# A change to a kernel

A Trainium2 kernel in Tile. Each change is traced through the code before it is run; then its result is given, and at the end why.

## The inputs

From the reference program:

~~~python
D_MODEL = 2048
BATCH = 1
SEQ = 256
DEPTH = 1
DIFF_WIDTH = D_MODEL // 2
SB_WIDTH = D_MODEL - DIFF_WIDTH
DIFF_QK_DIM = 64
DIFF_V_DIM = 2 * DIFF_QK_DIM
DIFF_HEADS = DIFF_WIDTH // DIFF_V_DIM
SB_HEAD_DIM = 128
SB_HEADS = SB_WIDTH // SB_HEAD_DIM
D_FF = 4 * D_MODEL
ROPE_THETA = 500000.0
ROPE_FRACTION_DEN = 4
BLOCK_Q = 128
NORM_EPS = 1e-6
NEG_INF = -1e30
PROJ_SPLITS = (
    2 * DIFF_HEADS * DIFF_QK_DIM,
    2 * DIFF_HEADS * DIFF_QK_DIM,
    DIFF_HEADS * DIFF_V_DIM,
    SB_HEADS * SB_HEAD_DIM,
    SB_HEADS * SB_HEAD_DIM,
    SB_HEADS * SB_HEAD_DIM,
)
PROJ_WIDTH = sum(PROJ_SPLITS)
kernel_name = "hymba_diff_stickbreaking_hybrid"
_first_inputs = setup_inputs
_narrow_inputs = setup_inputs
_drawn_inputs = setup_inputs
def setup_inputs(seed: int = 0) -> dict:
    key = jax.random.key(seed)
    ks = jax.random.split(key, 16)
    f32 = jnp.float32
    def normal(k, shape, scale):
        return jax.random.normal(k, shape, f32) * scale
    return {
        "x": normal(ks[0], (BATCH, SEQ, D_MODEL), 1.0),
        "ln1": 1.0 + normal(ks[1], (DEPTH, D_MODEL), 0.02),
        "w_in": normal(ks[2], (DEPTH, D_MODEL, PROJ_WIDTH), D_MODEL ** -0.5),
        "lambda_q1": normal(ks[3], (DEPTH, DIFF_QK_DIM), 0.1),
        "lambda_k1": normal(ks[4], (DEPTH, DIFF_QK_DIM), 0.1),
        "lambda_q2": normal(ks[5], (DEPTH, DIFF_QK_DIM), 0.1),
        "lambda_k2": normal(ks[6], (DEPTH, DIFF_QK_DIM), 0.1),
        "diff_head_norm": 1.0 + normal(ks[7], (DEPTH, DIFF_V_DIM), 0.02),
        "sb_head_norm": 1.0 + normal(ks[8], (DEPTH, SB_HEAD_DIM), 0.02),
        "w_out": normal(ks[9], (DEPTH, DIFF_WIDTH + SB_WIDTH, D_MODEL), (DIFF_WIDTH + SB_WIDTH) ** -0.5),
        "ln2": 1.0 + normal(ks[10], (DEPTH, D_MODEL), 0.02),
        "w_mlp_in": normal(ks[11], (DEPTH, D_MODEL, D_FF), D_MODEL ** -0.5),
        "w_mlp_out": normal(ks[12], (DEPTH, D_FF, D_MODEL), 0.2 * D_FF ** -0.5),
        "ln_f": 1.0 + normal(ks[13], (D_MODEL,), 0.02),
    }
def setup_inputs(seed=0):
    import zlib
    import numpy as np
    out = dict(_first_inputs(seed))
    spreads = {}
    factors = {'ln1': 2.785,
     'lambda_q1': 4.798,
     'lambda_k1': 3.482,
     'lambda_q2': 8.0,
     'diff_head_norm': 6.236,
     'sb_head_norm': 5.155,
     'ln2': 8.0,
     'ln_f': 2.775}
    for name, (base, spread) in spreads.items():
        noise = np.random.default_rng([zlib.crc32(name.encode()), seed]).standard_normal(out[name].shape)
        drawn = base * np.exp(spread * noise) if base else spread * noise
        out[name] = jnp.asarray(drawn.astype(out[name].dtype))
    for name, factor in factors.items():
        out[name] = (out[name] * factor).astype(out[name].dtype)
    return out
def setup_inputs(seed=0):
    out = dict(_narrow_inputs(seed))
    wider = {'lambda_q2': 12.0, 'diff_head_norm': 3.85, 'sb_head_norm': 3.8, 'ln_f': 3.12}
    for name, times in wider.items():
        mean = out[name].mean()
        out[name] = (mean + times * (out[name] - mean)).astype(out[name].dtype)
    return out
def setup_inputs(seed=0):
    import zlib
    import numpy as np
    out = dict(_drawn_inputs(seed))
    spreads = {}
    factors = {'lambda_q2': 6.33}
    for name, (base, spread) in spreads.items():
        noise = np.random.default_rng([zlib.crc32(name.encode()), seed]).standard_normal(out[name].shape)
        drawn = base * np.exp(spread * noise) if base else spread * noise
        out[name] = jnp.asarray(drawn.astype(out[name].dtype))
    for name, factor in factors.items():
        out[name] = (out[name] * factor).astype(out[name].dtype)
    return out
~~~

## The kernel

This version passes the check below.

~~~python
import math
from collections import deque
from contextlib import ExitStack
import concourse.bass as bass
import concourse.tile as tile
from concourse import mybir
from concourse.masks import make_identity
from concourse._compat import with_exitstack
F32 = mybir.dt.float32
F32R = mybir.dt.float32r
BF16 = mybir.dt.bfloat16
AF = mybir.ActivationFunctionType
ALU = mybir.AluOpType
AX = mybir.AxisListType
PSUM = bass.MemoryType.PSUM
P = 128
S = 256
D = 2048
DFF = 4 * D
NT = S // P
KT = D // P
NB = 512
CK = 4
HK = 2
HG = 4
EPS = 1e-6
TINY = 1e-36
NEG = -1e30
BIG = 2.0 ** 95
FMAX = 3.4028235e38
LN_IN = 2.0 ** -32
LN_OUT = -16.0 * math.log(2.0)
LAM_INIT = 0.8 - 0.6 * math.exp(-0.3 * 0)
W_BUFS = 3
S_BUFS = 4
START_ORDER = "x0 c0 x1 c1 m0 x2 c2 m1 c3 x3 m2 x4 c4 m3 c5 x5 m4 x6 c6 m5 c7 x7 m6"
WARM0, WARM1 = 5, 4
AHEAD = 3
@with_exitstack
def tile_hybrid_layer(
    ctx: ExitStack,
    tc: tile.TileContext,
    x: bass.AP,
    ln1: bass.AP,
    w_in: bass.AP,
    lambda_q1: bass.AP,
    lambda_k1: bass.AP,
    lambda_q2: bass.AP,
    lambda_k2: bass.AP,
    diff_head_norm: bass.AP,
    sb_head_norm: bass.AP,
    w_out: bass.AP,
    ln2: bass.AP,
    w_mlp_in: bass.AP,
    w_mlp_out: bass.AP,
    ln_f: bass.AP,
    rope: bass.AP,
    out: bass.AP,
):
    nc = tc.nc
    nc.scalar.preload_act_table_set("natural_log_exp_and_others")
    cpool = ctx.enter_context(tc.tile_pool(name="cpool", bufs=1))
    wpool = ctx.enter_context(tc.tile_pool(name="wpool", bufs=W_BUFS))
    spool = ctx.enter_context(tc.tile_pool(name="spool", bufs=S_BUFS))
    apool = ctx.enter_context(tc.tile_pool(name="apool", bufs=16))
    tiny = ctx.enter_context(tc.tile_pool(name="tiny", bufs=4))
    x_v = x[0].rearrange("(t p) c -> p t c", p=P)
    xt = [cpool.tile([P, NT, NB], F32, tag=f"x{nb}", name=f"x{nb}") for nb in range(4)]
    rows1 = cpool.tile([KT, P], F32, name="rows1")
    rows2 = cpool.tile([KT + 2, P], F32, name="rows2")
    lamv = cpool.tile([P, 4, 64], F32, name="lamv")
    rope_t = cpool.tile([P, NT, 2, 16], F32, name="rope_t")
    def small_loads():
        nc.sync.dma_start(rows2[0:KT, :], ln2[0].rearrange("(k p) -> k p", p=P))
        nc.sync.dma_start(rows2[KT:KT + 1, :], diff_head_norm)
        nc.sync.dma_start(rows2[KT + 1:KT + 2, :], sb_head_norm)
        nc.sync.dma_start(rope_t, rope)
        for i, l in enumerate((lambda_q1, lambda_k1, lambda_q2, lambda_k2)):
            nc.sync.dma_start(lamv[:, i, :], l[0].partition_broadcast(P))
    idle = cpool.tile([P, NB], BF16, name="idle")
    nc.vector.memset(idle, 0.0)
    ident = cpool.tile([P, P], F32, name="ident")
    make_identity(nc, ident)
    one_c = cpool.tile([P, 1], F32, name="one_c")
    nc.vector.memset(one_c, 1.0)
    eps_c = cpool.tile([P, 1], F32, name="eps_c")
    nc.vector.memset(eps_c, EPS * LN_IN)
    lnout_c = cpool.tile([P, 1], F32, name="lnout_c")
    nc.vector.memset(lnout_c, LN_OUT)
    three_c = cpool.tile([P, 1], F32, name="three_c")
    nc.vector.memset(three_c, 3.0)
    dmask = cpool.tile([P, 2 * P], F32, name="dmask")
    smask = cpool.tile([P, 2 * P], F32, name="smask")
    nc.gpsimd.memset(dmask, 0.0)
    nc.gpsimd.memset(smask, 0.0)
    for seg in (0, 1):
        for mask, base in ((dmask, 0), (smask, -1)):
            sl = mask[:, seg * P:(seg + 1) * P]
            nc.gpsimd.affine_select(out=sl, in_=sl, compare_op=ALU.is_ge, fill=NEG,
                                    base=base, pattern=[[-1, P]], channel_multiplier=1)
    def rsqrt_mean(ss, n, width, name, r, eps=EPS, most=FMAX):
        v = tiny.tile([P, n], F32, tag=f"v{n}", name=f"v_{name}")
        nc.vector.tensor_scalar(v, ss, 1.0 / width, eps, op0=ALU.mult, op1=ALU.add)
        nc.vector.tensor_scalar(v, v, TINY, BIG, op0=ALU.max, op1=ALU.min)
        lv = tiny.tile([P, n], F32, tag=f"lv{n}", name=f"lv_{name}")
        nc.scalar.activation(lv, v, AF.Ln, scale=LN_IN)
        r0 = tiny.tile([P, n], F32, tag=f"r0{n}", name=f"r0_{name}")
        nc.scalar.activation(r0, lv, AF.Exp, scale=-0.5, bias=lnout_c)
        a = tiny.tile([P, n], F32, tag=f"a{n}", name=f"a_{name}")
        nc.vector.scalar_tensor_tensor(a, v, -0.5, r0, op0=ALU.mult, op1=ALU.mult)
        nc.vector.tensor_tensor(a, a, r0, op=ALU.mult)
        nc.vector.scalar_tensor_tensor(a, a, 1.5, r0, op0=ALU.add, op1=ALU.mult)
        nc.vector.scalar_tensor_tensor(r, ss, most, a, op0=ALU.is_le, op1=ALU.mult)
    def split_pair(dst, ps, g, per_kt):
        if per_kt:
            for j in range(HK):
                nc.scalar.activation(dst[:, j, 0, :], ps[:, j * S:(j + 1) * S], AF.Copy, scale=g[:, j:j + 1])
            for j in range(HK):
                nc.vector.scalar_tensor_tensor(dst[:, j, 1, :], ps[:, j * S:(j + 1) * S], g[:, j:j + 1],
                                               dst[:, j, 0, :].bitcast(F32),
                                               op0=ALU.mult, op1=ALU.subtract)
        else:
            pv = ps.rearrange("p (k s) -> p k s", k=HK)
            nc.scalar.activation(dst[:, :, 0, :], pv, AF.Copy, scale=g)
            nc.vector.scalar_tensor_tensor(dst[:, :, 1, :], pv, g,
                                           dst[:, :, 0, :].bitcast(F32),
                                           op0=ALU.mult, op1=ALU.subtract)
    jobs = []
    chunks = []
    def add_chunk(view, products, after=None, pools=None):
        c = len(chunks)
        chunks.append(view)
        nh = CK // HK
        for h in range(nh):
            jobs.append((c, h, products, after if h == nh - 1 else None, pools))
    wt = {}
    sp = {}
    mlp = {"n": 0}
    state = {"dma": 0, "conv": 0, "job": 0, "ahead": AHEAD}
    def issue_dma():
        c = state["dma"]
        if c < len(chunks):
            pool = mlp["w"] if "w" in mlp and c % 2 else wpool
            t = pool.tile([P, CK, NB], F32, tag="w", name=f"w{c}")
            if c == 0:
                for h in range(2):
                    cs = slice(h * S, (h + 1) * S)
                    nc.sync.dma_start(xt[0][:, :, cs], x_v[:, :, cs])
                    if h == 0:
                        nc.sync.dma_start(rows1, ln1[0].rearrange("(k p) -> k p", p=P))
                    nc.sync.dma_start(t[:, h * HK:(h + 1) * HK, :], chunks[0][:, h * HK:(h + 1) * HK, :])
            else:
                if c < len(xt):
                    nc.sync.dma_start(xt[c], x_v[:, :, c * NB:(c + 1) * NB])
                step = HK if c == 1 else CK
                for k in range(0, CK, step):
                    ks = slice(k, k + step)
                    nc.sync.dma_start(t[:, ks, :], chunks[c][:, ks, :])
            if c == 3:
                small_loads()
            wt[c] = t
            state["dma"] += 1
    def issue_conv():
        i = state["conv"]
        if i >= len(jobs):
            return
        c, h, _, _, pools = jobs[i]
        state["conv"] += 1
        if c is None:
            return
        w = wt[c][:, h * HK:(h + 1) * HK, :]
        pool = mlp["split"] if "split" in mlp and i % 3 == 2 else spool
        ph, pl = pools or ((pool, "wh"), (pool, "wl"))
        wh = ph[0].tile([P, HK, NB], F32R, tag=ph[1], name=f"wh{i}")
        for j in (range(HK) if i == 0 else (slice(0, HK),)):
            state["wh"] = nc.scalar.copy(wh[:, j], w[:, j])
        wl = pl[0].tile([P, HK, NB], F32R, tag=pl[1], name=f"wl{i}")
        for j in (range(HK) if i == 0 else (slice(0, HK),)):
            state["wl"] = nc.vector.tensor_tensor(wl[:, j], w[:, j], wh[:, j].bitcast(F32), op=ALU.subtract)
        sp[i] = (wh, wl)
        if h == CK // HK - 1:
            del wt[c]
            issue_dma()
    side = deque()
    hooks = {}
    def tick(n=2):
        for task in list(side)[:n]:
            try:
                next(task)
            except StopIteration:
                side.remove(task)
    def run_jobs(upto, nside=3):
        while state["job"] < upto:
            i = state["job"]
            if i in hooks:
                hooks[i]()
            while state["conv"] < min(i + 1 + state["ahead"], len(jobs)):
                issue_conv()
            c, h, products, after, _ = jobs[i]
            products(h, *sp.pop(i, (None, None)))
            if after is not None:
                after()
            tick(nside)
            if n_proj <= i < n_out0:
                tick(nside)
            state["job"] += 1
    def products_acc(get_acc, act, k0, first, last):
        def f(h, wh, wl):
            acc = get_acc()
            for j in range(HK):
                kt = k0 + h * HK + j
                a = act(kt)
                for t in range(NT):
                    st = slice(t * P, (t + 1) * P)
                    s0 = first and h == 0 and j == 0
                    s1 = last and h == CK // HK - 1 and j == HK - 1
                    nc.tensor.matmul(acc[t], a[:, 0, st], wh[:, j, :], start=s0, stop=False)
                    nc.tensor.matmul(acc[t], a[:, 0, st], wl[:, j, :], start=False, stop=False)
                    state["mm"] = nc.tensor.matmul(acc[t], a[:, 1, st], wh[:, j, :], start=False, stop=s1)
        return f
    xs = [None] * (KT // HK)
    mixT = [None] * (KT // HK)
    def act_xs(kt):
        return xs[kt // HK][:, kt % HK]
    def act_mix(kt):
        while mixT[kt // HK] is None:
            tick()
        return mixT[kt // HK][:, kt % HK]
    ps_acc = ctx.enter_context(tc.tile_pool(name="ps_acc", bufs=4, space=PSUM))
    ps_tp = ctx.enter_context(tc.tile_pool(name="ps_tp", bufs=1, space=PSUM))
    attn = ExitStack()
    ap_ = attn.enter_context(tc.tile_pool(name="attn", bufs=2))
    ps_sc = attn.enter_context(tc.tile_pool(name="ps_sc", bufs=1, space=PSUM))
    ps_o = attn.enter_context(tc.tile_pool(name="ps_o", bufs=1, space=PSUM))
    def norm_columns(rows, n, name):
        gps = ps_sc.tile([P, n], F32, tag="sc", name=f"ps_{name}")
        nc.tensor.transpose(gps, rows, ident[:n, :n])
        g = cpool.tile([P, n], F32, name=name)
        nc.vector.tensor_copy(g, gps)
        return g
    gT = {}
    def keep_clock_up(n, name):
        warm = ps_acc.tile([P, NB], F32, tag="acc", name=f"warm_{name}")
        for _ in range(n):
            nc.tensor.matmul(warm, idle[:, :P], idle, start=True, stop=True)
    ghd = cpool.tile([P, 1], F32, name="ghd")
    lamc = cpool.tile([P, 2], F32, name="lamc")
    epsc = cpool.tile([P, 1], F32, name="epsc")
    mostc = cpool.tile([P, 1], F32, name="mostc")
    ss1 = cpool.tile([P, NT, 4], F32, name="ss1")
    rstd1 = cpool.tile([P, NT], F32, name="rstd1")
    rstd_dq = cpool.tile([P, NT], F32, name="rstd_dq")
    rstd_sq = cpool.tile([P, NT], F32, name="rstd_sq")
    def sumsq(dst, src, name):
        junk = cpool.tile([P, NB], F32, tag="junk", name=f"junk_{name}")
        nc.scalar.activation(junk, src, AF.Square, accum_out=dst)
    def x_pair(p2):
        if p2 == 0:
            gT[1] = norm_columns(rows1, KT, "g1T")
        pool, tag = ((ps_tp, "tp"), (ps_o, "o"))[p2 % 2]
        tp = pool.tile([P, HK * S], F32, tag=tag, name=f"xtp{p2}")
        for j in range(HK):
            kt = p2 * HK + j
            for t in range(NT):
                nc.tensor.transpose(tp[:, j * S + t * P:j * S + (t + 1) * P],
                                    xt[kt // 4][:, t, (kt % 4) * P:(kt % 4 + 1) * P], ident)
        if p2 == 0:
            keep_clock_up(WARM1, "b")
        xs[p2] = apool.tile([P, HK, 2, S], F32R, tag="act", name=f"xs{p2}")
        split_pair(xs[p2], tp, gT[1][:, p2 * HK:(p2 + 1) * HK], True)
    def x_norm():
        for nb in range(4):
            for t in range(NT):
                sumsq(ss1[:, t, nb:nb + 1], xt[nb][:, t, :], f"x{nb}{t}")
        ss1t = tiny.tile([P, NT], F32, tag="sst", name="ss1t")
        nc.vector.tensor_reduce(ss1t, ss1, axis=AX.X, op=ALU.add)
        rsqrt_mean(ss1t, NT, D, "rstd1", rstd1)
        nc.vector.tensor_scalar_mul(rstd_dq, rstd1, 64.0 ** -0.5)
        nc.vector.tensor_scalar_mul(rstd_sq, rstd1, 128.0 ** -0.5)
    def parameters():
        g = norm_columns(rows2, KT + 2, "g2T")
        gT[2] = g
        nc.vector.tensor_scalar_mul(ghd, g[:, KT:KT + 1], 1.0 - LAM_INIT)
        lamp = cpool.tile([P, 2, 64], F32, name="lamp")
        nc.vector.tensor_tensor(lamp, lamv[:, 0::2, :], lamv[:, 1::2, :], op=ALU.mult)
        lams = cpool.tile([P, 2], F32, name="lams")
        nc.vector.tensor_reduce(lams, lamp, axis=AX.X, op=ALU.add)
        lame = cpool.tile([P, 2], F32, name="lame")
        nc.scalar.activation(lame, lams, AF.Exp)
        neglam = cpool.tile([P, 1], F32, name="neglam")
        nc.vector.scalar_tensor_tensor(neglam, lame[:, 1:2], -LAM_INIT, lame[:, 0:1],
                                       op0=ALU.add, op1=ALU.subtract)
        size = cpool.tile([P, 1], F32, name="lamsize")
        nc.vector.scalar_tensor_tensor(size, neglam, -1.0, neglam, op0=ALU.mult, op1=ALU.max)
        nc.vector.tensor_scalar_max(size, size, 1.0)
        c = lamc[:, 0:1]
        nc.vector.reciprocal(c, size)
        nc.vector.tensor_tensor(lamc[:, 1:2], neglam, c, op=ALU.mult)
        nc.vector.scalar_tensor_tensor(epsc, c, EPS, c, op0=ALU.mult, op1=ALU.mult)
        nc.vector.scalar_tensor_tensor(mostc, c, FMAX, c, op0=ALU.mult, op1=ALU.mult)
    def x_norm_parameters():
        with ExitStack() as st:
            st.enter_context(tc.issue_after(state["wh"].ins))
            st.enter_context(tc.issue_after(state["wl"].ins))
            st.enter_context(tc.issue_after(state["mm"].ins))
            x_norm()
            parameters()
    hooks[KT // HK - 1] = x_norm_parameters
    def turn(dst, bl, src, engines):
        for t in range(NT):
            nc.vector.transpose(bl[:, t].rearrange("p f (k b) -> p f k b", b=32),
                                src[t].rearrange("p (k f a) -> p f k a", k=4, f=4))
        dv = dst.rearrange("p (t i) k b -> p t i (k b)", t=NT)
        for i in range(4):
            for f in range(4):
                engines[(i * 4 + f) % len(engines)].dma_start(
                    dv[f * 32:(f + 1) * 32, :, i, :], bl[i * 32:(i + 1) * 32, :, f, :])
    grp = {}
    def prep_task(kind):
        src = grp[kind, "src"]
        if kind[0] == "d":
            rotary(src, ap_.tile([P, 2, NT, 8, 16], F32, tag="bl", name=f"bl_{kind}", bufs=1))
        yield
        dst = ap_.tile([P, HG, S], F32, tag="qkT", name=f"T_{kind}", bufs=4)
        dv = dst.rearrange("p k (t i b) -> p t i k b", t=NT, i=4)
        sv = src.rearrange("p t (k f a) -> p t f k a", k=HG, f=4)
        for i in range(4):
            for f in range(4):
                nc.vector.transpose(dv[f * 32:(f + 1) * 32, :, i], sv[i * 32:(i + 1) * 32, :, f])
            yield
        grp[kind] = dst
    def rotary(src, scratch):
        v = src.rearrange("p t (g c) -> p t g c", c=64)
        cs = rope_t[:, :, 0:1, :]
        sn = rope_t[:, :, 1:2, :]
        ro, rs = scratch[:, 0], scratch[:, 1]
        for t in range(NT):
            nc.vector.tensor_tensor(ro[:, t, :, 0:8], v[:, t, :, 8:16],
                                    sn[:, t, :, 0:8].broadcast_to([P, 8, 8]), op=ALU.mult)
            nc.vector.tensor_tensor(ro[:, t, :, 8:16], v[:, t, :, 0:8],
                                    sn[:, t, :, 8:16].broadcast_to([P, 8, 8]), op=ALU.mult)
            nc.vector.tensor_tensor(rs[:, t], v[:, t, :, 0:16],
                                    cs[:, t].broadcast_to([P, 8, 16]), op=ALU.mult)
            nc.vector.tensor_tensor(v[:, t, :, 0:16], ro[:, t], rs[:, t], op=ALU.add)
    def finish_pair(o, g, kt2, name, **norm):
        ov = o.rearrange("p (g c) -> p g c", c=P)
        sq = ap_.tile([P, 4, P], F32, tag="sq", name=f"sq_{name}", bufs=1)
        nc.scalar.activation(sq, ov, AF.Square)
        ss = tiny.tile([P, 4], F32, tag="hss", name=f"hss_{name}")
        nc.vector.tensor_reduce(ss, sq, axis=AX.X, op=ALU.add)
        r = tiny.tile([P, 4], F32, tag="hr", name=f"hr_{name}")
        rsqrt_mean(ss, 4, P, name, r, **norm)
        on = ap_.tile([P, 4, P], F32, tag="on", name=f"on_{name}", bufs=1)
        nc.vector.tensor_tensor(on, ov, r.unsqueeze(2).broadcast_to([P, 4, P]), op=ALU.mult)
        yield
        tp = ps_tp.tile([P, 2 * S], F32, tag="tp", name=f"mtp_{name}")
        for i in range(4):
            nc.tensor.transpose(tp[:, i * P:(i + 1) * P], on[:, i, :], ident)
        yield
        mixT[kt2] = apool.tile([P, HK, 2, S], F32R, tag="act", name=f"mixT{kt2}")
        split_pair(mixT[kt2], tp, g, False)
    def diff_task(gi):
        while f"dk{gi}" not in grp:
            yield
        qT, kT = grp[f"dq{gi}"], grp[f"dk{gi}"]
        wTs = {}
        done = 0
        def values(h):
            v = grp[f"dv{gi}", "src"]
            nm, wT = wTs.pop(h)
            if h % 2 == 0:
                wTs["o"] = ps_o.tile([P, 512], F32, tag="o", name=f"o_{nm}")
            o = wTs["o"]
            pv_products(o, h, [wT[:, S:S + P]], [wT[:, 0:P], wT[:, P:S]], v)
            if h % 2 == 1:
                yield
                yield from finish_pair(o, ghd, (gi * HG + h) // 2, nm, eps=epsc, most=mostc)
        for h in range(HG):
            nm = f"d{gi}{h}"
            sc = ps_sc.tile([P, 2, 512], F32, tag="sc", name=f"sc_{nm}")
            for cs, qs, ks, last in ((slice(0, S), slice(P, S), slice(0, S), False),
                                     (slice(S, S + P), slice(0, P), slice(0, P), True)):
                for m in range(2):
                    dm = slice(m * 64, (m + 1) * 64)
                    nc.tensor.matmul(sc[:, m, cs], qT[dm, h, qs], kT[dm, h, ks],
                                     start=not last, stop=last, skip_group_check=True)
            yield
            nc.vector.tensor_tensor(sc[:, :, P:3 * P], sc[:, :, P:3 * P],
                                    dmask.unsqueeze(1).broadcast_to([P, 2, 2 * P]), op=ALU.add)
            nm4 = tiny.tile([P, 2, 2], F32, tag="nmax", name=f"nmax_{nm}")
            nc.vector.tensor_reduce(nm4[:, 1, :], sc[:, :, 0:S], axis=AX.X, op=ALU.max, negate=True)
            nc.vector.tensor_reduce(nm4[:, 0, :], sc[:, :, S:S + P], axis=AX.X, op=ALU.max, negate=True)
            e = ap_.tile([P, 2, 3 * P], F32, tag="e", name=f"e_{nm}", bufs=2)
            es = tiny.tile([P, 2, 2], F32, tag="es", name=f"es_{nm}")
            segs = {1: slice(0, S), 0: slice(S, S + P)}
            for qt in (1, 0):
                for m in range(2):
                    nc.scalar.activation(e[:, m, segs[qt]], sc[:, m, segs[qt]], AF.Exp,
                                         bias=nm4[:, qt, m:m + 1],
                                         accum_out=es[:, qt, m:m + 1])
            er = tiny.tile([P, 2, 2], F32, tag="er", name=f"er_{nm}")
            nc.vector.reciprocal(er, es)
            nc.vector.tensor_tensor(er, er, lamc.unsqueeze(1).broadcast_to([P, 2, 2]), op=ALU.mult)
            w = e[:, 0, :]
            for qt in (1, 0):
                s = segs[qt]
                nc.vector.tensor_scalar_mul(e[:, 1, s], e[:, 1, s], er[:, qt, 1:2])
                nc.vector.scalar_tensor_tensor(w[:, s], w[:, s], er[:, qt, 0:1], e[:, 1, s],
                                               op0=ALU.mult, op1=ALU.add)
            yield
            tp = ps_tp.tile([P, 2 * S], F32, tag="tp", name=f"wtp_{nm}")
            for i in range(3):
                nc.tensor.transpose(tp[:, i * P:(i + 1) * P], w[:, i * P:(i + 1) * P], ident)
            wT = ap_.tile([P, 3 * P], F32, tag="wT", name=f"wT_{nm}", bufs=4)
            nc.scalar.copy(wT, tp[:, :3 * P])
            wTs[h] = (nm, wT)
            yield
            if (f"dv{gi}", "src") in grp:
                yield from values(done)
                done += 1
        while (f"dv{gi}", "src") not in grp:
            yield
        while done < HG:
            yield from values(done)
            done += 1
    def pv_products(o, h, lhs0, lhs1, v):
        for qt, lhs in ((0, lhs0), (1, lhs1)):
            c0 = ((h % 2) * 2 + qt) * P
            for kb, l in enumerate(lhs):
                nc.tensor.matmul(o[:, c0:c0 + P], l, v[:, kb, h * P:(h + 1) * P],
                                 start=kb == 0, stop=kb == len(lhs) - 1)
    def sb_task(gi):
        while f"sk{gi}" not in grp:
            yield
        qT, kT = grp[f"sq{gi}"], grp[f"sk{gi}"]
        for hp in range(HG // 2):
            nm = f"s{gi}{hp}"
            sc = ps_sc.tile([P, 2, 512], F32, tag="sc", name=f"sc_{nm}")
            for hh in range(2):
                h = hp * 2 + hh
                nc.tensor.matmul(sc[:, hh, 0:S], qT[:, h, P:S], kT[:, h, 0:S],
                                 start=True, stop=False, skip_group_check=True)
                nc.tensor.matmul(sc[:, hh, S:S + P], qT[:, h, 0:P], kT[:, h, 0:P],
                                 start=False, stop=True, skip_group_check=True)
            yield
            nc.vector.tensor_tensor(sc[:, :, P:3 * P], sc[:, :, P:3 * P],
                                    smask.unsqueeze(1).broadcast_to([P, 2, 2 * P]), op=ALU.add)
            z = sc[:, :, :3 * P]
            t = ap_.tile([P, 2, 3 * P], F32, tag="e", name=f"t_{nm}", bufs=2)
            nc.scalar.activation(t, z, AF.Abs)
            nc.scalar.activation(t, t, AF.Exp, scale=-1.0)
            nc.scalar.activation(t, t, AF.Ln, bias=one_c)
            u = ap_.tile([P, 2, 3 * P], F32, tag="th", name=f"u_{nm}", bufs=1)
            nc.scalar.activation(u, z, AF.Relu)
            yield
            a = ap_.tile([P, 2, 3 * P], F32, tag="tl", name=f"a_{nm}", bufs=1)
            for hh in range(2):
                for s in (slice(0, S), slice(S, S + P)):
                    nc.vector.tensor_tensor_scan(a[:, hh, s][:, ::-1], u[:, hh, s][:, ::-1], t[:, hh, s][:, ::-1],
                                                 0.0, op0=ALU.add, op1=ALU.add)
            nc.vector.tensor_tensor(a, z, a, op=ALU.subtract)
            nc.scalar.activation(a, a, AF.Exp)
            yield
            while (f"sv{gi}", "src") not in grp:
                yield
            v = grp[f"sv{gi}", "src"]
            o = ps_o.tile([P, 512], F32, tag="o", name=f"o_{nm}")
            aT2 = ap_.tile([P, 2, 3 * P], F32, tag="th", name=f"aT_{nm}", bufs=1)
            for hh in range(2):
                tp = ps_tp.tile([P, 2 * S], F32, tag="tp", name=f"atp_{nm}{hh}")
                for i in range(3):
                    nc.tensor.transpose(tp[:, i * P:(i + 1) * P], a[:, hh, i * P:(i + 1) * P], ident)
                aT = aT2[:, hh, :]
                nc.scalar.copy(aT, tp[:, :3 * P])
                yield
                pv_products(o, hp * 2 + hh, [aT[:, S:S + P]], [aT[:, 0:P], aT[:, P:S]], v)
            yield
            yield from finish_pair(o, gT[2][:, KT + 1:KT + 2], KT // HK // 2 + (gi * HG + hp * 2) // 2, nm)
    cols = {"dq": 0, "dk": 1024, "dv": 2048, "sq": 3072, "sk": 4096, "sv": 5120}
    order = "dq0 dk0 dv0 sq0 sk0 sv0 dq1 dk1 sq1 sk1 sv1 dv1".split()
    def proj_block(kind):
        c0 = cols[kind[:2]] + int(kind[2]) * NB
        acc = {}
        def get_acc():
            if not acc:
                for t in range(NT):
                    acc[t] = ps_acc.tile([P, NB], F32, tag="acc", name=f"acc_{kind}{t}")
            return acc
        def after():
            isv = kind[1] == "v"
            dst = ap_.tile([P, NT, NB], F32, tag="v" if isv else "qk", name=f"src_{kind}",
                           bufs=2)
            sc_ = {"dq": rstd_dq, "sq": rstd_sq}.get(kind[:2], rstd1)
            for t in range(NT):
                nc.scalar.activation(dst[:, t, :], acc[t], AF.Copy, scale=sc_[:, t:t + 1])
            grp[kind, "src"] = dst
            if not isv:
                side.append(prep_task(kind))
            if kind[:2] == "dk":
                side.append(diff_task(int(kind[2])))
            if kind[:2] == "sk":
                side.append(sb_task(int(kind[2])))
        for c in range(KT // CK):
            view = w_in[0, c * CK * P:(c + 1) * CK * P, c0:c0 + NB].rearrange("(k p) n -> p k n", p=P)
            add_chunk(view, products_acc(get_acc, act_xs, c * CK, c == 0, c == KT // CK - 1),
                      after if c == KT // CK - 1 else None)
    for kind in order:
        proj_block(kind)
    n_proj = len(jobs)
    oacc = {}
    def get_oacc(nb):
        def f():
            if nb not in oacc:
                oacc[nb] = [ps_acc.tile([P, NB], F32, tag="acc", name=f"oacc{nb}{t}") for t in range(NT)]
            return oacc[nb]
        return f
    ss2 = cpool.tile([P, NT, 4], F32, name="ss2")
    xs2 = [None] * (KT // HK)
    def x2_task(nb):
        x2T = mlp["sb"].tile([P, NT * 4, 4, 32], F32, tag="hT", name=f"x2T{nb}", bufs=1)
        bl = mlp["sb"].tile([P, NT, 4, 4 * 32], F32, tag="bl", name=f"x2bl{nb}", bufs=1)
        turn(x2T, bl, [xt[nb][:, t, :] for t in range(NT)], [nc.sync, nc.gpsimd])
        yield
        yield
        for p2 in range(nb * 2, nb * 2 + 2):
            xs2[p2] = apool.tile([P, HK, 2, S], F32R, tag="act", name=f"xs2_{p2}")
            hi = [xs2[p2][:, j, 0, :].rearrange("p (i b) -> p i b", b=32) for j in range(HK)]
            lo = [xs2[p2][:, j, 1, :].rearrange("p (i b) -> p i b", b=32) for j in range(HK)]
            for j in range(HK):
                k, g = p2 % 2 * HK + j, gT[2][:, p2 * HK + j:p2 * HK + j + 1]
                nc.scalar.activation(hi[j], x2T[:, :, k, :], AF.Copy, scale=g)
            for j in range(HK):
                k, g = p2 % 2 * HK + j, gT[2][:, p2 * HK + j:p2 * HK + j + 1]
                nc.vector.scalar_tensor_tensor(lo[j], x2T[:, :, k, :], g, hi[j].bitcast(F32),
                                               op0=ALU.mult, op1=ALU.subtract)
            yield
    def oafter(nb):
        def f():
            for t in range(NT):
                nc.vector.tensor_tensor(xt[nb][:, t, :], xt[nb][:, t, :], oacc[nb][t], op=ALU.add)
            side.append(x2_task(nb))
            for t in range(NT):
                sumsq(ss2[:, t, nb:nb + 1], xt[nb][:, t, :], f"x2{nb}{t}")
        return f
    def out_chunk(nb, c, first, last):
        view = w_out[0, c * CK * P:(c + 1) * CK * P, nb * NB:(nb + 1) * NB].rearrange("(k p) n -> p k n", p=P)
        add_chunk(view, products_acc(get_oacc(nb), act_mix, c * CK, first, last),
                  oafter(nb) if last else None)
    ready = (0, 2, 3, 1)
    for c0, c1 in ((0, 2), (2, 3), (3, 4)):
        for nb in (0, 1):
            for i in range(c0, c1):
                out_chunk(nb, ready[i], i == 0, i == len(ready) - 1)
        if c1 == 3:
            n_out0 = len(jobs)
    for nb in (2, 3):
        for c in range(KT // CK):
            out_chunk(nb, c, c == 0, c == KT // CK - 1)
    n_out = len(jobs)
    def act_xs2(kt):
        while xs2[kt // HK] is None:
            tick()
        return xs2[kt // HK][:, kt % HK]
    def bank(name):
        i = mlp["n"] % 7
        mlp["n"] += 1
        pool = mlp["ps"] if i < 3 else ps_acc
        return pool.tile([P, NB], F32, tag="acc", name=name)
    FQ = 4
    FG = DFF // FQ // NB
    aT = {}
    ss3 = cpool.tile([P, NT, 5], F32, name="ss3")
    rs2 = {}
    def in_group(q, g):
        f0 = (q * FG + g) * NB
        acc = {}
        def get_acc():
            if not acc:
                for t in range(NT):
                    acc[t] = bank(f"ia{q}{g}{t}")
            return acc
        def turn_task():
            hT = mlp["sb"].tile([P, NT * 4, 4, 32], F32, tag="hT", name=f"hT{q}{g}", bufs=1)
            bl = mlp["sb"].tile([P, NT, 4, 4 * 32], F32, tag="bl", name=f"bl{q}{g}", bufs=1)
            turn(hT, bl, [acc[t] for t in range(NT)], [nc.sync, nc.gpsimd])
            yield
            nc.vector.scalar_tensor_tensor(hT, hT, 0.0, hT, op0=ALU.max, op1=ALU.mult)
            for kk in range(2):
                pair = apool.tile([P, HK, 2, S], F32R, tag="act", name=f"aT{q}{g}{kk}")
                s = hT[:, :, kk * 2:kk * 2 + 2, :].rearrange("p i k b -> p k i b")
                hi = pair[:, :, 0, :].rearrange("p k (i b) -> p k i b", b=32)
                lo = pair[:, :, 1, :].rearrange("p k (i b) -> p k i b", b=32)
                nc.scalar.copy(hi, s)
                nc.vector.tensor_tensor(lo, s, hi.bitcast(F32), op=ALU.subtract)
                aT[q, g * 2 + kk] = pair
                yield
        def after():
            side.append(turn_task())
            tick(1)
        for c in range(KT // CK):
            view = w_mlp_in[0, c * CK * P:(c + 1) * CK * P, f0:f0 + NB].rearrange("(k p) n -> p k n", p=P)
            add_chunk(view, products_acc(get_acc, act_xs2, c * CK, c == 0, c == KT // CK - 1),
                      after if c == KT // CK - 1 else None)
    def out_group(q, nb):
        acc = {}
        def get_acc():
            if not acc:
                for t in range(NT):
                    acc[t] = bank(f"ma{q}{nb}{t}")
            return acc
        def act(kt):
            while (q, kt // 2) not in aT:
                tick()
            return aT[q, kt // 2][:, kt % 2]
        def after():
            for t in range(NT):
                residual(nb, t, acc[t], slice(0, NB))
                if q == FQ - 1:
                    square_sum(nb, t, slice(0, NB), nb)
                    nc.vector.tensor_tensor(xt[nb][:, t, :], xt[nb][:, t, :],
                                            lnf_t[:, nb * NB:(nb + 1) * NB], op=ALU.mult)
        r0 = q * (DFF // FQ)
        views = [w_mlp_out[0, r0 + c * CK * P:r0 + (c + 1) * CK * P,
                           nb * NB:(nb + 1) * NB].rearrange("(k p) n -> p k n", p=P)
                 for c in range(KT // CK)]
        if (q, nb) != (FQ - 1, 3):
            for c in range(KT // CK):
                add_chunk(views[c], products_acc(get_acc, act, c * CK, c == 0, c == KT // CK - 1),
                          after if c == KT // CK - 1 else None)
            return
        kept = {}
        half = NB // 2
        def passes(o, t, cs, kt, w):
            a = act(kt)
            wh, wl = w
            st = slice(t * P, (t + 1) * P)
            j = kt % HK
            nc.tensor.matmul(o, a[:, 0, st], wh[:, j, cs], start=kt == 0, stop=False)
            nc.tensor.matmul(o, a[:, 0, st], wl[:, j, cs], start=False, stop=False)
            nc.tensor.matmul(o, a[:, 1, st], wh[:, j, cs], start=False, stop=kt == KT - 1)
        def first_token_tile(c):
            def f(h, wh, wl):
                kept[c * (CK // HK) + h] = (wh, wl)
                for j in range(HK):
                    passes(get_acc()[0], 0, slice(0, NB), c * CK + h * HK + j, (wh, wl))
            return f
        def first_done():
            residual(nb, 0, acc[0], slice(0, NB))
            base = square_base(0, nb)
            square_sum(nb, 0, slice(0, NB), nb)
            finish_tokens(0, base)
        def second_token_tile(hc):
            def f(h, wh, wl):
                o = acc[1] if hc == 0 else bank("ma_last")
                cs = slice(hc * half, (hc + 1) * half)
                for kt in range(KT):
                    passes(o[:, :half], 1, cs, kt, kept[kt // HK])
                residual(nb, 1, o[:, :half], cs)
                if hc == 1:
                    base = square_base(1, nb + 1)
                square_sum(nb, 1, cs, nb + hc)
                if hc == 1:
                    finish_tokens(1, base)
            return f
        act_tag = (apool, "act")
        for c in range(KT // CK):
            add_chunk(views[c], first_token_tile(c), first_done if c == KT // CK - 1 else None,
                      (act_tag, act_tag) if c < 2 else None)
        for hc in range(2):
            jobs.append((None, 0, second_token_tile(hc), None, None))
    def residual(nb, t, acc, cs):
        y = xt[nb][:, t, cs]
        nc.vector.scalar_tensor_tensor(y, acc, rs2["r"][:, t:t + 1], y, op0=ALU.mult, op1=ALU.add)
    def square_sum(nb, t, cs, i):
        y = xt[nb][:, t, cs]
        junk = cpool.tile([P, NB], F32, tag="junk", name=f"junk3{nb}{t}{i}")
        nc.scalar.activation(junk[:, cs], y, AF.Square, accum_out=ss3[:, t, i:i + 1])
    def square_base(t, n):
        b = tiny.tile([P, 1], F32, tag="sqb", name=f"sqb{t}")
        nc.vector.tensor_reduce(b, ss3[:, t, 0:n], axis=AX.X, op=ALU.add)
        return b
    def finish_tokens(t, base):
        last = ss3[:, t, 3 + t:4 + t]
        vm = tiny.tile([P, 1], F32, tag="fvm", name=f"fvm{t}")
        nc.vector.tensor_scalar(vm, last, base, BIG, op0=ALU.add, op1=ALU.min)
        lv = tiny.tile([P, 1], F32, tag="flv", name=f"flv{t}")
        nc.scalar.activation(lv, vm, AF.Ln, bias=eps_c, scale=LN_IN / D)
        r0 = tiny.tile([P, 1], F32, tag="fr0", name=f"fr0{t}")
        nc.scalar.activation(r0, lv, AF.Exp, scale=-0.5, bias=lnout_c)
        v = tiny.tile([P, 1], F32, tag="fv", name=f"fv{t}")
        nc.vector.tensor_scalar(v, vm, 1.0 / D, EPS, op0=ALU.mult, op1=ALU.add)
        ok = tiny.tile([P, 1], F32, tag="fok", name=f"fok{t}")
        nc.vector.tensor_scalar(ok, last, base, FMAX, op0=ALU.add, op1=ALU.is_le)
        nc.vector.tensor_scalar_mul(ok, ok, -0.5)
        a = tiny.tile([P, 1], F32, tag="fa", name=f"fa{t}")
        nc.vector.tensor_tensor(a, v, r0, op=ALU.mult)
        nc.vector.scalar_tensor_tensor(a, a, r0, three_c, op0=ALU.mult, op1=ALU.subtract)
        rf = cpool.tile([P, 1], F32, tag=f"rf{t}", name=f"rf{t}")
        nc.vector.scalar_tensor_tensor(rf, a, r0, ok, op0=ALU.mult, op1=ALU.mult)
        o_v = out[0, t * P:(t + 1) * P, :]
        h = NB // 2
        pieces = [(nc.vector, 0, 0, h), (nc.scalar, 1, 0, NB), (nc.vector, 0, h, NB), (nc.vector, 2, 0, NB),
                  (nc.vector, 3, 0, NB)]
        for eng, nb, c0, c1 in pieces:
            y = xt[nb][:, t, c0:c1]
            cs = slice(nb * NB + c0, nb * NB + c1)
            if nb == 3:
                nc.vector.scalar_tensor_tensor(y, y, rf, lnf_t[:, cs], op0=ALU.mult, op1=ALU.mult)
            elif eng is nc.scalar:
                nc.scalar.activation(y, y, AF.Copy, scale=rf)
            else:
                nc.vector.tensor_scalar_mul(y, y, rf)
            (nc.scalar if eng is nc.scalar else nc.sync).dma_start(o_v[:, cs], y)
    for q in range(FQ):
        for g in range(FG):
            in_group(q, g)
        for nb in range(4):
            out_group(q, nb)
    for _ in range(W_BUFS):
        issue_dma()
    with tc.manual_schedule(engines={mybir.EngineType.PE, mybir.EngineType.Activation, mybir.EngineType.DVE}):
        state["ahead"] = 0
        keep_clock_up(WARM0, "a")
        for step in START_ORDER.split():
            {"x": x_pair, "c": lambda i: issue_conv(), "m": lambda i: run_jobs(i + 1)}[step[0]](int(step[1]))
    state["ahead"] = AHEAD
    run_jobs(n_out0)
    while any(m is None for m in mixT):
        tick()
    attn.close()
    mlp["sb"] = ctx.enter_context(tc.tile_pool(name="mlp_sb", bufs=3))
    mlp["ps"] = ctx.enter_context(tc.tile_pool(name="mlp_ps", bufs=3, space=PSUM))
    lnf_t = mlp["sb"].tile([P, D], F32, tag="lnf", name="lnf_t", bufs=1)
    nc.sync.dma_start(lnf_t, ln_f.partition_broadcast(P))
    mlp["w"] = ctx.enter_context(tc.tile_pool(name="mlp_w", bufs=W_BUFS))
    gap = ctx.enter_context(tc.tile_pool(name="mlp_gap", bufs=1))
    gap.tile([P, 352], F32, name="mlp_gap")
    mlp["split"] = ctx.enter_context(tc.tile_pool(name="mlp_split", bufs=2))
    for _ in range(W_BUFS):
        issue_dma()
    state["ahead"] = AHEAD + 2
    run_jobs(n_out)
    ss2t = cpool.tile([P, NT], F32, name="ss2t")
    nc.vector.tensor_reduce(ss2t, ss2, axis=AX.X, op=ALU.add)
    rr2 = cpool.tile([P, NT], F32, name="rr2")
    nc.vector.tensor_scalar(rr2, ss2t, 1.0 / D, EPS, op0=ALU.mult, op1=ALU.add)
    nc.vector.reciprocal(rr2, rr2)
    rs2["r"] = rr2
    run_jobs(len(jobs))
def _rope_table():
    import numpy as np
    inv = np.float32(500000.0) ** (-np.arange(0, 16, 2, dtype=np.float32) / np.float32(16))
    ang = np.arange(S, dtype=np.float32)[:, None] * inv.astype(np.float32)[None, :]
    c, s = np.cos(ang.astype(np.float64)), np.sin(ang.astype(np.float64))
    t = np.stack([np.concatenate([c, c], 1), np.concatenate([-s, s], 1)], 1).astype(np.float32)
    return np.ascontiguousarray(t.reshape(NT, P, 2, 16).transpose(1, 0, 2, 3))
_INS = ['x', 'ln1', 'w_in', 'lambda_q1', 'lambda_k1', 'lambda_q2', 'lambda_k2', 'diff_head_norm',
        'sb_head_norm', 'w_out', 'ln2', 'w_mlp_in', 'w_mlp_out', 'ln_f']
_OUTS = [((1, 256, 2048), 'float32')]
def kernel(**inputs):
    import numpy as _np
    import concourse.bacc as _bacc
    import concourse.tile as _tile
    from concourse import mybir as _mybir
    from concourse.bass_utils import run_bass_kernel_spmd as _run
    nc = _bacc.Bacc("TRN2", target_bir_lowering=False, num_devices=1)
    arrays, args = {}, []
    tensors = [(name, inputs[name]) for name in _INS] + [("rope", _rope_table())]
    for name, a in tensors:
        a = _np.ascontiguousarray(a)
        arrays[f"in_{name}_dram"] = a
        args.append(nc.dram_tensor(f"in_{name}_dram", a.shape, _mybir.dt.from_np(a.dtype), kind="ExternalInput").ap())
    for i, (shape, dtype) in enumerate(_OUTS):
        dt = _mybir.dt.from_np(_np.dtype(dtype))
        args.append(nc.dram_tensor(f"out_{i}_dram", shape, dt, kind="ExternalOutput").ap())
    with _tile.TileContext(nc, schedule_with_timeline_sim=True) as tc:
        tile_hybrid_layer(tc, *args)
    r = _run(nc, [arrays], core_ids=[0])
    got = tuple(r.results[0][f"out_{i}_dram"] for i in range(len(_OUTS)))
    return got[0]
~~~

## The check

Each version is built for the chip and then run in the instruction-level simulator with its race detector on. The run must end, and the outputs must be finite and agree with the reference within bounds. A version can fail by a data race, a semaphore race, a deadlock, NaN or inf, wrong values, a read of memory that it has not written, or a refusal by the build. The simulator fills memory that was never written with NaN and refuses most reads of bytes that still belong to an earlier tile. Tile gives a tile its slot at its first write; tiles of one tag take their slots in the order in which the code first writes them, while other ready work may be reordered; a deadlock over slots is found when the kernel is built.

## Change 1, to the kernel above

~~~diff
--- before.py
+++ after.py
@@ -477,7 +477,7 @@
             yield
             yield from finish_pair(o, gT[2][:, KT + 1:KT + 2], KT // HK // 2 + (gi * HG + hp * 2) // 2, nm)
     cols = {"dq": 0, "dk": 1024, "dv": 2048, "sq": 3072, "sk": 4096, "sv": 5120}
-    order = "dq0 dk0 dv0 sq0 sk0 sv0 dq1 dk1 sq1 sk1 sv1 dv1".split()
+    order = "sq0 sk0 sv0 dq0 dk0 dv0 sq1 sk1 dq1 dk1 sv1 dv1".split()
     def proj_block(kind):
         c0 = cols[kind[:2]] + int(kind[2]) * NB
         acc = {}
@@ -546,7 +546,7 @@
         view = w_out[0, c * CK * P:(c + 1) * CK * P, nb * NB:(nb + 1) * NB].rearrange("(k p) n -> p k n", p=P)
         add_chunk(view, products_acc(get_oacc(nb), act_mix, c * CK, first, last),
                   oafter(nb) if last else None)
-    ready = (0, 2, 3, 1)
+    ready = (2, 0, 3, 1)
     for c0, c1 in ((0, 2), (2, 3), (3, 4)):
         for nb in (0, 1):
             for i in range(c0, c1):
~~~

### Trace

1. Hunk by hunk.
 - Hunk 1 permutes `order`: the sb group 0 blocks now precede the diff ones, and `sq1 sk1` precede `dq1 dk1`. It shifts the trace times of `prep_task`, `diff_task` and `sb_task`, and so the order in which tags `qk`, `v`, `qkT`, `e`, `sq`, `on` (SBUF) and `sc`, `o`, `tp` (PSUM, bufs=1) are requested.
 - Hunk 2 sets `ready = (2, 0, 3, 1)`: the K chunk order of `w_out` for nb 0 and 1.

2. Hunk 2: is each chunk paired with its activation? `out_chunk(nb, ready[i], i == 0, ...)` uses the same c for the view and for `products_acc(..., c * CK, ...)`. Chunk 2 reads mixT[4], mixT[5] (sb group 0), and chunk 0 reads mixT[0], mixT[1]. The start flag falls on i=0 and the stop flag on i=3. Only the summation order changes.

3. Does the first block get its scale? Block sq0 is jobs 0..7. `hooks[7]` issues `x_norm()`, which writes `rstd_sq`, before `after()` of job 7 reads it. `parameters()` writes gT[2] there too, and `rope_t` is loaded long before dq0. This closes.

4. Side-task timing, eight jobs per block, one `tick(3)` per job. A prep takes six steps.
 - sk0 ends at job 15, its prep at 20. sb0 runs A (scores) 20, B 21, C 22, D (o, aT2, first tp) 23 with sv0 there, E (pv 0) 24, F (pv 1) 25, G (`sq`, `on`) 26, H (mtp) 27, then split plus A 28, through 36.
 - dk0 ends at 39, its prep at 44. diff0 runs 44..62.
 - T_sq1 is the fifth `qkT` tile, written from job 56. T_sq0's readers ended at 28. Group 0 has no overlap between the two kinds of task.

5. Group 1. sk1 ends at job 63, so sb1 enters `side` first: prep ends at 68, A 68, B 69, C 70, then it waits for sv1 (job 87). dk1 ends at 79, its prep at 84, with `side` = [sb1, diff1].
 - sb1 hp0: D 87, E 88, F 89, G 90, H 91; hp1: A 92, B 93, C 94, D 95.
 - diff1, three steps per head, dv1 absent until job 95: h0 84-86, h1 87-89, h2 90-92, h3 93-95. Four `wT` tiles fill bufs=4, which fits.
 - `sc`: A 92 by sb1, then the diff h3 scores at 93 wait for C 94. C needs `tl` and `th`, whose previous readers are E 88 and F 89, so there is no cycle here.

6. From job 96, `n_proj <= i < n_out0` gives two ticks a job. Both tasks step in each, sb1 first.
 - 96 first tick: sb1 E, `pv_products` first writes o_s11. Then diff1 resumes after `wTs[h] = (nm, wT)`. dv1's src exists, so `values(0)` traces the first write of o_d10. The head loop ends, and `values(1)` adds its products and yields.
 - 96 second tick: sb1 F (pv 1). diff1 enters `finish_pair`: `nc.scalar.activation(sq, ov, AF.Square)` into sq_d11, then on_d11.
 - 97 first tick: sb1 G: `finish_pair` requests sq_s11 and on_s11.

7. Question: can those orders all be met? Tag `o` has one buffer (`name="ps_o", bufs=1`), so o_d10 needs o_s11 released. The last readers of o_s11 are its Square into sq_s11 and the multiply into on_s11. Tag `sq` has bufs=1 and is requested as sq_d11, then sq_s11. sq_s11 therefore waits for sq_d11 to be written and released, and sq_d11 is the square of o_d10, which waits for o_s11. This is a closed cycle: o_d10 → o_s11 → sq_s11 → sq_d11 → o_d10. Reordering ready work does not help, since tiles of one tag are first written in code order.

8. Might the earlier order cross likewise? There diff1 enters `side` first and finishes its four heads at 79. At 95 it traces the o_d10 products, and it reaches `sq` at 96 first tick. sb1 writes its o at 96 first tick and reaches `sq` at 97. Both tags have diff before sb, so there is no cycle. The new order gives sb, diff on `o` but diff, sb on `sq`.

9. Could ticks inside `act_mix` change this? Jobs 96 and 97 read mixT[4] and mixT[5], present since 28 and 36. Extra ticks would also step both tasks in the same alternation.

10. Forecast: arithmetic and flags are sound. The deciding fault is the slot cycle between `o` and `sq`, certain on every schedule and found at build before any value is compared.

Verdict before the run: it deadlocks (chance of passing: 4 in 100).

### Result

The version deadlocked.

~~~text
DeadlockException: Deadlock detected!
Tile o_d10_2725 (needed by I-2726, InstMatmult from kernel.py::430) is waiting for a slot of tag 'o' of pool 'ps_o' (bufs=1); all of that tag's slots are held by o_s11_2684.
Tile wh110_2995 (needed by I-2996, InstTensorCopy from kernel.py::176) is waiting for a slot of tag 'wh' of pool 'spool' (bufs=4); all of that tag's slots are held by wh105_2909, wh107_2943, wh108_2961, wh109_2977.
Tile w58_3032 (needed by I-3033, InstDMACopy from kernel.py::158) is waiting for a slot of tag 'w' of pool 'wpool' (bufs=3); all of that tag's slots are held by w55_2913, w56_2947, w57_2981.
If the tiles on a line above must be live at the same time, raise bufs= for their tag or give some of them another tag.
  line 776, in kernel: with _tile.TileContext(nc, schedule_with_timeline_sim=True) as tc:
~~~

## Trying a fix

Step 7 found it: `o_d10` waits for the one `ps_o` slot, held by `o_s11`. `on` crosses as `sq` does, and PSUM's eight banks are full. So `o` must be claimed in the trace until `on` has been computed; the `wh` and `w` lines follow.

~~~diff
--- before.py
+++ after.py
@@ -353,4 +353,5 @@
         on = ap_.tile([P, 4, P], F32, tag="on", name=f"on_{name}", bufs=1)
         nc.vector.tensor_tensor(on, ov, r.unsqueeze(2).broadcast_to([P, 4, P]), op=ALU.mult)
+        grp["o"] = False
         yield
         tp = ps_tp.tile([P, 2 * S], F32, tag="tp", name=f"mtp_{name}")
@@ -370,4 +371,7 @@
             nm, wT = wTs.pop(h)
             if h % 2 == 0:
+                while grp.get("o"):
+                    yield
+                grp["o"] = True
                 wTs["o"] = ps_o.tile([P, 512], F32, tag="o", name=f"o_{nm}")
             o = wTs["o"]
@@ -465,4 +469,7 @@
                 yield
             v = grp[f"sv{gi}", "src"]
+            while grp.get("o"):
+                yield
+            grp["o"] = True
             o = ps_o.tile([P, 512], F32, tag="o", name=f"o_{nm}")
             aT2 = ap_.tile([P, 2, 3 * P], F32, tag="th", name=f"aT_{nm}", bufs=1)
~~~

At job 96 diff1 now waits; sb1 traces `sq_s11` and `on_s11` in the first tick of 97, and only then is `o_d10` written. All three tags run sb before diff. A claim holder waits for no other claim, so tracing ends. The last mixT tile comes near job 100, well before chunk 1 needs it. No memory is added; the remaining risk is another crossing of `tp` or `on`, and the recounted ticks show none. Chance of passing: 92 in 100.

The patched version passed the check.

The run confirms that the claim on `o` removes the ring; the patched version was not run on a chip. The patch cures the fault and keeps both hunks, tested together only. diff1's first two products are now traced one job later. "So `o` must be claimed" is too strong: separate tags for the `sq` and `on` of the two kinds of task, and also for the `tiny` tiles that `finish_pair` and `rsqrt_mean` write for them, would break this ring too, if SBUF has room. Second buffers for `sq` and `on` would not, since `sq_s11` would still be first written after `sq_d11`. That the `wh` and `w` lines follow was presumed; the run fits it.

## Why change 1 failed

The check's text gives the rule: tiles of one tag are first written in code order. So where a task holds the one slot of a tag until it has written, from that tile, a tile of a second tag, all tasks have to take the two tags in the same order, however many buffers the second has. Before the change, the `order` list protected these lines: diff1 entered `side` before sb1 and had all four heads traced by job 79, so it reached both `o` and `sq` before sb1's second pair of heads.

On a chip. The build stops while the instructions are being ordered, so no program exists and nothing reaches a chip.

The trace in hindsight. The forecast was right, by the real cause. Steps 5 to 7 decided it and hold on a recount; step 7 names `sq`, and `on` crosses in the same way. Step 8 holds for the first kernel, though it left out o_d12 against sq_s11, which makes no ring because sq_d13 follows sq_s11. Step 9 holds: mixT[4] and mixT[5] exist from jobs 28 and 36. The message shows the `o` edge; the `sq` edge rests on the code, and the patched version, which aligns the tags, passed.

To carry over. When a change moves interleaved generator tasks that share tags, list the first writes of each shared tag tick by tick. Where a tile waits for a slot, check that the tiles which the slot's holder must still write before its release come, in their own tags, before the tiles that depend on the waiting one.
